# A change to a kernel

A Trainium2 kernel in Tile. Each change is traced through the code before it is run; then its result is given, and at the end why.

## The inputs

From the reference program:

~~~python
D_MODEL = 2048
BATCH = 1
SEQ = 512
DEPTH = 1
ATTN_WIDTH = D_MODEL // 2
HEAD_DIM_ATTN = 128
N_HEADS_ATTN = ATTN_WIDTH // HEAD_DIM_ATTN
DILATION_PATTERNS = ((128, 1), (512, 4), (2048, 16))
RET_WIDTH = D_MODEL // 2
N_HEADS_RET = 4
RET_V_DIM = RET_WIDTH // N_HEADS_RET
RET_QK_DIM = RET_V_DIM // 2
RET_CHUNK = 128
MIX_WIDTH = ATTN_WIDTH + RET_WIDTH
IN_SPLIT_SIZES = (ATTN_WIDTH, ATTN_WIDTH, ATTN_WIDTH, ATTN_WIDTH,
                  N_HEADS_RET * RET_QK_DIM, N_HEADS_RET * RET_QK_DIM, RET_WIDTH, RET_WIDTH)
IN_PROJ_WIDTH = sum(IN_SPLIT_SIZES)
IN_SPLIT_IDX = tuple(int(i) for i in np.cumsum(IN_SPLIT_SIZES)[:-1])
NORM_EPS = 1e-6
MASK_VALUE = -1e30
kernel_name = "hybrid_dilated_attn_retention_encoder"
_drawn_inputs = setup_inputs
def setup_inputs(seed: int = 0) -> dict:
    key = jax.random.key(seed)
    ks = jax.random.split(key, 10)
    f32 = jnp.float32
    x = jax.random.normal(ks[0], (BATCH, SEQ, D_MODEL), f32)
    c = jax.random.normal(ks[1], (BATCH, D_MODEL), f32)
    norm_gain = 1.0 + 0.02 * jax.random.normal(ks[2], (DEPTH, D_MODEL), f32)
    w_ada = 0.5 * D_MODEL ** -0.5 * jax.random.normal(ks[3], (DEPTH, D_MODEL, 3 * D_MODEL), f32)
    b_ada = 0.02 * jax.random.normal(ks[4], (DEPTH, 3 * D_MODEL), f32)
    w_in = D_MODEL ** -0.5 * jax.random.normal(ks[5], (DEPTH, D_MODEL, IN_PROJ_WIDTH), f32)
    w_out = MIX_WIDTH ** -0.5 * jax.random.normal(ks[6], (DEPTH, MIX_WIDTH, D_MODEL), f32)
    gamma = 1.0 - jnp.exp2(-5.0 - jnp.arange(N_HEADS_RET, dtype=f32))
    base_logit = jnp.log(gamma) - jnp.log1p(-gamma)
    ret_decay_logit_f = base_logit[None] + 0.1 * jax.random.normal(ks[7], (DEPTH, N_HEADS_RET), f32)
    ret_decay_logit_b = base_logit[None] + 0.1 * jax.random.normal(ks[8], (DEPTH, N_HEADS_RET), f32)
    final_gain = 1.0 + 0.02 * jax.random.normal(ks[9], (D_MODEL,), f32)
    return {"x": x, "c": c, "norm_gain": norm_gain, "w_ada": w_ada, "b_ada": b_ada,
            "w_in": w_in, "w_out": w_out, "ret_decay_logit_f": ret_decay_logit_f,
            "ret_decay_logit_b": ret_decay_logit_b, "final_gain": final_gain}
def setup_inputs(seed=0):
    import zlib
    import numpy as np
    out = dict(_drawn_inputs(seed))
    spreads = {}
    factors = {'norm_gain': 8.0, 'b_ada': 3.662, 'final_gain': 2.789}
    for name, (base, spread) in spreads.items():
        noise = np.random.default_rng([zlib.crc32(name.encode()), seed]).standard_normal(out[name].shape)
        drawn = base * np.exp(spread * noise) if base else spread * noise
        out[name] = __import__('jax').numpy.asarray(drawn.astype(out[name].dtype))
    for name, factor in factors.items():
        out[name] = (out[name] * factor).astype(out[name].dtype)
    return out
~~~

## The kernel

This version passes the check below. Parts that the changes do not touch are left out, as marked.

~~~python
import math
from contextlib import ExitStack
import concourse.bass as bass
import concourse.tile as tile
from concourse import mybir
from concourse.masks import make_identity
from concourse._compat import with_exitstack
F32 = mybir.dt.float32
F32R = mybir.dt.float32r
I32 = mybir.dt.int32
AF = mybir.ActivationFunctionType
ALU = mybir.AluOpType
AX = mybir.AxisListType
PSUM = bass.MemoryType.PSUM
P = 128
D = 2048
S = 512
NT = S // P
NK = D // P
HD = 128
N_HEADS_A = 8
RET_V = 256
EPS = 1e-6
SLOPES = [2.0 ** (-8.0 * (h + 1.0) / N_HEADS_A) for h in range(N_HEADS_A)]
SCALE = HD ** -0.5
MASK = -1e30
TW = 2 * S - P
OFF = S - P
OFF_QA, OFF_KA, OFF_VA, OFF_ZA = 0, 1024, 2048, 3072
OFF_QR, OFF_KR, OFF_VR, OFF_ZR = 4096, 4608, 5120, 6144
UC = 256
CHUNKS = [1, 2, 2, 3, 4, 4]
N_PERSIST = 2
MORE_AT, MORE = 2, 5
ADA_SPAN = 0.65
TAB_SPAN = 16
WARM = 4, 1, 1
FIRST_W = OFF_KA + UC
LAG = 3
LATE = 10, 23, 25, 27
ENDS = {1: (0.72, 0.86), 2: (0.68, 0.82)}
RAW, RAW1, WB, LOOK, LEAD, LEAD0, LEAD1, EB, YB = 3, 3, 3, 2, 4, 2, 8, 1, 22
LINE = 16
GR = 2
GATE_RATE = 0.9
N_FIRST = 13
AR = 3
@with_exitstack
def trunk_kernel(ctx, tc, x, c, norm_gain, w_ada, b_ada, w_in, w_out, dec_f, dec_b, final_gain, out):
    nc = tc.nc
    x2, o2 = x[0], out[0]
    wi, wo, wa = w_in[0], w_out[0], w_ada[0]
    const = ctx.enter_context(tc.tile_pool(name="const", bufs=1))
    wp = ctx.enter_context(tc.tile_pool(name="wp", bufs=2))
    psP = ctx.enter_context(tc.tile_pool(name="psP", bufs=4, space=PSUM))
    psA = ctx.enter_context(tc.tile_pool(name="psA", bufs=3, space=PSUM))
    psM = ctx.enter_context(tc.tile_pool(name="psM", bufs=1, space=PSUM))
    small = ctx.enter_context(tc.tile_pool(name="small", bufs=8))
    def bank(pool, nm):
        return pool.tile([P, 512], F32, tag="b", name=nm)
    turn = [0]
    def bank4(nm):
        turn[0] += 1
        return bank(psA if turn[0] % 4 else psM, nm)
    def f32(ap):
        return ap.bitcast(F32)
    early = {"on": True, "n": 0, "lead": LEAD0}
    def raw_tile():
        early["n"] += 1
        if early["on"] and early["n"] % 2 == 0:
            return aap.tile([P, 1024], F32, tag="raw1", name="raw1", bufs=RAW1)
        return wp.tile([P, 1024], F32, tag="raw", name="raw", bufs=RAW)
    def rsqrt_mean(dst, ss, inv_n, n):
        ms = small.tile([P, 4], F32, tag="ms", name="ms")
        nc.vector.tensor_scalar(ms[:, :n], ss, inv_n, EPS, op0=ALU.mult, op1=ALU.add)
        nc.gpsimd.tensor_tensor(dst, ms[:, :n], mhalf[:, :n], op=ALU.pow)
    def mm3(o, lh, ll, rh, rl, start, stop, swap=False):
        nc.tensor.matmul(o, lh, rh, start=start, stop=False, skip_group_check=True)
        for a, b in ((ll, rh), (lh, rl)) if swap else ((lh, rl), (ll, rh)):
            nc.tensor.matmul(o, a, b, start=False, stop=stop and b is (rl if swap else rh), skip_group_check=True)
    hp_scope = ExitStack()
    hp = hp_scope.enter_context(tc.tile_pool(name="hp", bufs=1, side="right"))
    hh = [hp.tile([P, S], F32R, name=f"hh{k}") for k in range(NK)]
    groups = [range(sum(CHUNKS[:i]), sum(CHUNKS[: i + 1])) for i in range(len(CHUNKS))]
    xt_tiles = {i: hp.tile([P, len(g), S], F32, tag=f"g{i}", name=f"xT{i}") for i, g in enumerate(groups) if i}
    xT = {k: xt_tiles[i][:, k - groups[i][0], :] for i in xt_tiles for k in groups[i]}
    hl = [None] * NK
    xn_scope = ExitStack()
    aap = xn_scope.enter_context(tc.tile_pool(name="aap", bufs=2, side="right"))
    x3_scope = ExitStack()
    x3p = x3_scope.enter_context(tc.tile_pool(name="x3p", bufs=1, side="right"))
    x_scope = ExitStack()
    xp = x_scope.enter_context(tc.tile_pool(name="xp", bufs=1, side="right"))
    c_row = xp.tile([NK, P], F32, name="c_row")
    bg_row = xp.tile([48, P], F32, name="bg_row")
    raw0 = [xp.tile([P, NK, P], F32, name=f"raw0{b}") for b in range(2)]
    xn = [(x3p if t == 3 else xp).tile([P, D], F32, name=f"xt{t}") for t in range(NT)]
    def load0(q, b, i):
        q.dma_start(
            raw0[b][:, i * 8 : (i + 1) * 8],
            wa[i * 8 * P : (i + 1) * 8 * P, b * D : b * D + P].rearrange("(a p) f -> p a f", p=P),
        )
    nc.gpsimd.dma_start(c_row, c.rearrange("b (k p) -> (b k) p", p=P))
    for q, t, a, b in ((nc.scalar, 0, 0, 1024), (nc.sync, 0, 1024, D), (nc.scalar, 1, 0, D), (nc.scalar, 2, 0, D)):
        q.dma_start(xn[t][:, a:b], x2[t * P : (t + 1) * P, a:b])
    for i in range(2):
        for b in range(2):
            load0(nc.sync, b, i)
    nc.sync.dma_start(xn[3], x2[3 * P : S, :])
    raw_w = raw_tile()
    nc.sync.dma_start(raw_w[:, : 2 * UC], wi[0:P, FIRST_W : FIRST_W + 2 * UC])
    ssx = const.tile([P, NT, 2], F32, name="ssx")
    rsx = const.tile([P, NT], F32, name="rsx")
    ident = const.tile([P, P], F32, name="ident")
    make_identity(nc, ident)
    ones = const.tile([P, P], F32, name="ones")
    nc.gpsimd.memset(ones, 1.0)
    ones_r = const.tile([P, 1], F32R, name="ones_r")
    mhalf = const.tile([P, 4], F32, name="mhalf")
    nc.gpsimd.memset(mhalf, -0.5)
    mln2 = const.tile([P, 1], F32, name="mln2")
    nc.gpsimd.memset(mln2, -math.log(2.0))
    nc.gpsimd.dma_start(bg_row[0:32, :], b_ada[:, 0 : 2 * D].rearrange("b (k p) -> (b k) p", p=P))
    nc.gpsimd.dma_start(bg_row[32:48, :], norm_gain.rearrange("b (k p) -> (b k) p", p=P))
    ct = const.tile([P, NK], F32, name="ct")
    ce = const.tile([P, NK], F32, name="ce")
    av = const.tile([P, NK], F32, name="av")
    sv = const.tile([P, NK], F32, name="sv")
    md = const.tile([P, 2 * NK], F32, name="md")
    pin = tc.keep_in_program_order
    marks = {}
    def after(ins, ref):
        tc.add_manual_dep(
            ins.ins,
            ref.ins.name,
            mybir.DependencyInfo(mybir.DependencyClass.NoSync, mybir.DependencyReason.DATA),
            reason="after",
        )
    def conv(src, n, at, pin_low=None):
        both = wp.tile([P, 1024 + 128], F32R, tag="w", name="w", bufs=WB)
        hi, lo = both[:, at : at + 512], both[:, at + 512 : at + 1024]
        dh, dl = hi[:, :n], lo[:, :n]
        if len(src.shape) == 3:
            dh = dh.rearrange("p (k f) -> p k f", k=src.shape[1])
            dl = dl.rearrange("p (k f) -> p k f", k=src.shape[1])
        c1 = nc.scalar.copy(dh, src)
        if pin_low is not None:
            pin_low.append(lambda: pin(nc.vector.tensor_tensor(dl, src, f32(dh), op=ALU.subtract)))
            pin(c1)
            return hi, lo
        c2 = nc.vector.tensor_tensor(dl, src, f32(dh), op=ALU.subtract)
        marks["prev"], marks["split"] = marks.get("split", c2), c2
        marks["conv"] = marks.get("conv", 0) + 1
        if marks["conv"] < 3:
            after(c1, marks["hh"])
            after(c2, marks["hl"])
        return hi, lo
    def make_h(k, nk, k_first):
        tmp = aap.tile([P, S], F32, tag="ht", name="ht", bufs=4)
        a, b = av[:, k : k + 1], sv[:, k : k + 1]
        ins = nc.scalar.activation(hh[k], xT[k], AF.Identity, scale=a, bias=b)
        if k_first == 1:
            marks["hh"] = ins
            nc.vector.tensor_scalar(tmp, xT[k], a, b, op0=ALU.mult, op1=ALU.add)
        else:
            nc.scalar.activation(tmp, xT[k], AF.Identity, scale=a, bias=b)
        tmps[k] = tmp
    def make_hl(k, nk, k_first):
        if k == k_first:
            i = [g[0] for g in groups].index(k)
            new = hp.tile([P, nk, S], F32R, tag=f"g{i}", name=f"hl{k}")
            for j in range(nk):
                hl[k + j] = new[:, j, :]
        nc.vector.tensor_tensor(hl[k], tmps[k], f32(hh[k]), op=ALU.subtract)
    tmps = {}
    def h_pieces(k0, nk):
        return [(lambda f=f, k=k: f(k, nk, k0)) for f in (make_h, make_hl) for k in range(k0, k0 + nk)]
    def ada_pieces(k0, nk, ends=None):
        n = nk * P
        acc = aap.tile([P, 2, 4 * P], F32, tag="aacc", name="aacc")
        npc = 2048 // (2 * n)
        raws = {}
        def load(kr):
            raw = aap.tile([P, 2048], F32, tag="araw", name="araw", bufs=AR)
            rv = raw[:, : npc * 2 * n].rearrange("p (a b f) -> p a b f", a=npc, b=2)
            src = wa[kr * P : (kr + npc) * P, 0 : 2 * D].rearrange(
                "(a p) (b f) -> p a b f", p=P, b=2
            )[:, :, :, k0 * P : k0 * P + n]
            for b in range(2):
                nc.sync.dma_start(rv[:, :, b], src[:, :, b])
            raws[kr] = rv
        def add(kr, only=None):
            rv = raws[kr]
            for a in range(npc) if only is None else [only]:
                if kr + a == 0:
                    first = nc.scalar.activation(acc[:, :, :n], rv[:, a], AF.Copy, scale=ct[:, 0:1])
                    if k0 in (1, 3):
                        after(first, marks["hh"])
                else:
                    ins = nc.vector.scalar_tensor_tensor(
                        acc[:, :, :n], rv[:, a], ct[:, kr + a : kr + a + 1], acc[:, :, :n],
                        op0=ALU.mult, op1=ALU.add,
                    )
                    if only is not None:
                        after(ins, marks["prev"])
                    if k0 in (1, 3) and kr + a == 1:
                        after(ins, marks["hl"])
        def sums():
            ks = slice(k0, k0 + nk)
            sl = slice(NK + k0, NK + k0 + nk)
            if k0 == 1:
                ps = bank(psM, "psm")
                for b in range(2):
                    for j in range(nk):
                        nc.tensor.matmul(
                            ps[:, b * nk + j : b * nk + j + 1], acc[:, b, j * P : (j + 1) * P], ones[:, 0:1],
                            start=b + j == 0, stop=b + j == nk, skip_group_check=True,
                        )
                nc.vector.tensor_tensor(sv[:, ks], ps[:, 0:nk], bg[:, ks], op=ALU.add)
                nc.vector.tensor_tensor(av[:, ks], ps[:, nk : 2 * nk], bg[:, sl], op=ALU.add)
                marks["hl"] = nc.vector.tensor_tensor(
                    av[:, ks], av[:, ks], bg[:, 32 + k0 : 32 + k0 + nk], op=ALU.mult
                )
                return
            for b in range(2):
                if b == 0 or nk > 2:
                    ps = bank(psM, "psm")
                    o = 0
                for j in range(nk):
                    cs = slice(o + j * P, o + (j + 1) * P)
                    nc.tensor.transpose(ps[:, cs], acc[:, b, j * P : (j + 1) * P], ident)
                for j in range(nk):
                    junk = aap.tile([P, P], F32, tag="junk", name="junk")
                    col = b * NK + k0 + j
                    cs = slice(o + j * P, o + (j + 1) * P)
                    nc.scalar.activation(junk, ps[:, cs], AF.Identity, accum_out=md[:, col : col + 1])
                o += nk * P
            nc.vector.tensor_tensor(sv[:, ks], md[:, ks], bg[:, ks], op=ALU.add)
            nc.vector.tensor_tensor(av[:, ks], md[:, sl], bg[:, sl], op=ALU.add)
            nc.vector.tensor_tensor(av[:, ks], av[:, ks], bg[:, 32 + k0 : 32 + k0 + nk], op=ALU.mult)
        krs = list(range(0, NK, npc))
        def row(r):
            add(krs[r // npc], r % npc)
            if r % npc == npc - 1 and r // npc + AR < len(krs):
                load(krs[r // npc + AR])
        if ends:
            n_items, rows_end, h_end = ends
            at = [i - 5 for i in range(AR)] + [r * rows_end * n_items / NK - 0.5 for r in range(NK)]
            fs = [lambda i=i: load(krs[i]) for i in range(AR)] + [lambda r=r: row(r) for r in range(NK)]
            hs = h_pieces(k0, nk)
            s = (rows_end + 0.04) * n_items
            at += [s] + [s + 0.3 + (h_end * n_items - s) * j / len(hs) for j in range(len(hs))]
            return list(zip(at, fs + [sums] + hs))
        def step(i):
            if i >= AR:
                add(krs[i - AR])
            if i < len(krs):
                load(krs[i])
        return (
            [(lambda i=i: step(i)) for i in range(len(krs) + AR)]
            + [sums]
            + h_pieces(k0, nk)
        )
    bg = const.tile([P, 48], F32, name="bg")
    def turn_rows():
        pin(nc.tensor.transpose(ps0[:, 64:112], bg_row, ident[0:48, 0:48]))
    def rows():
        pin(nc.vector.tensor_copy(bg, ps0[:, 64:112]))
        pin(nc.vector.tensor_scalar_add(bg[:, 16:32], bg[:, 16:32], 1.0))
    def silu_c_pe():
        pin(nc.tensor.transpose(ps0[:, 0:NK], c_row, ident[0:NK, 0:NK]))
    def silu_c():
        pin(nc.scalar.activation(ce, ps0[:, 0:NK], AF.Exp, scale=-1.0))
        pin(nc.vector.tensor_scalar_add(ce, ce, 1.0))
        pin(nc.vector.reciprocal(ce, ce))
        pin(nc.vector.tensor_tensor(ct, ps0[:, 0:NK], ce, op=ALU.mult))
    psa = bank(psA, "psa")
    psk = bank(psA, "psk")
    ps0 = bank(psA, "ps0")
    psk3 = bank(psM, "psk3")
    row0 = xp.tile([1, 2 * P], F32, name="row0")
    def sums0(b, i):
        for a in range(8 * i, 8 * i + 8):
            pin(
                nc.tensor.matmul(
                    psa[0:1, b * P : (b + 1) * P], ct[:, a : a + 1], raw0[b][:, a, :],
                    start=a + b == 0, stop=a == NK - 1, skip_group_check=True,
                )
            )
    def sums0_turned():
        pin(nc.scalar.copy(row0, psa[0:1, 0 : 2 * P]))
        for b in range(2):
            pin(nc.tensor.transpose(psa[:, 256 + b : 257 + b], row0[:, b * P : (b + 1) * P], ident[0:1, 0:1]))
    def shift_scale0():
        pin(nc.vector.tensor_tensor(sv[:, 0:1], psa[:, 256:257], bg[:, 0:1], op=ALU.add))
        pin(nc.vector.tensor_tensor(av[:, 0:1], psa[:, 257:258], bg[:, NK : NK + 1], op=ALU.add))
        pin(nc.vector.tensor_tensor(av[:, 0:1], av[:, 0:1], bg[:, 32:33], op=ALU.mult))
    def squares_a(t):
        sa = xp.tile([P, 1024], F32, tag="sqa", name="sqa")
        marks["sq"] = pin(nc.scalar.activation(sa, xn[t][:, 0:1024], AF.Square, accum_out=ssx[:, t, 0:1]))
    def squares(t):
        sd = aap.tile([P, 1024], F32, tag="aacc", name="sqd")
        v = xn[t][:, 1024:2048]
        pin(nc.vector.tensor_tensor_reduce(sd, v, v, 1.0 / D, EPS, ALU.mult, ALU.add, ssx[:, t, 1:2]))
    def factor(t):
        ms = small.tile([P, 1], F32, tag="ms1", name="ms1", bufs=2)
        pin(
            nc.vector.scalar_tensor_tensor(
                ms, ssx[:, t, 0:1], 1.0 / D, ssx[:, t, 1:2], op0=ALU.mult, op1=ALU.add
            )
        )
        nc.gpsimd.tensor_tensor(rsx[:, t : t + 1], ms, mhalf[:, 0:1], op=ALU.pow)
    def scaled(t, a, b):
        v = xn[t][:, a:b]
        marks["sc"] = pin(nc.vector.tensor_scalar_mul(v, v, rsx[:, t : t + 1]))
    psx = {}
    def k0_part(t):
        o = psk3[:, 0:P] if t == 3 else psk[:, t * P : (t + 1) * P]
        pin(nc.tensor.transpose(o, xn[t][:, 0:P], ident))
    BANKS = (1, 5), (5, 8), (8, 12), (12, 16)
    def turned(t, b, late=False):
        ps = psx[t, b] = bank(psM if late else psP, "psx")
        for k in range(*BANKS[b]):
            j = k - BANKS[b][0]
            ins = nc.tensor.transpose(ps[:, j * P : (j + 1) * P], xn[t][:, k * P : (k + 1) * P], ident)
            if not late:
                pin(ins)
    def evacuated(t, b, eng, late=False):
        k0, k1 = BANKS[b]
        for i, g in enumerate(groups):
            lo, hi = max(g[0], k0), min(g[-1] + 1, k1)
            if i and lo < hi:
                dst = xt_tiles[i][:, lo - g[0] : hi - g[0], t * P : (t + 1) * P]
                src = psx[t, b][:, (lo - k0) * P : (hi - k0) * P].rearrange("p (k f) -> p k f", k=hi - lo)
                marks[eng] = eng(dst, src)
                if not late:
                    pin(marks[eng])
    act, dve = nc.scalar.copy, nc.vector.tensor_copy
    hl[0] = hp.tile([P, 1, S], F32R, tag="g0", name="hl0")[:, 0, :]
    tmp0 = aap.tile([P, S], F32, tag="ht", name="ht", bufs=4)
    def h0_high(cols, src):
        marks["hh"] = pin(nc.scalar.activation(hh[0][:, cols], src, AF.Identity, scale=av[:, 0:1], bias=sv[:, 0:1]))
    def h0_sum(cols, src):
        pin(nc.vector.tensor_scalar(tmp0[:, cols], src, av[:, 0:1], sv[:, 0:1], op0=ALU.mult, op1=ALU.add))
    def h0_low(cols):
        marks["hl"] = pin(nc.vector.tensor_tensor(hl[0][:, cols], tmp0[:, cols], f32(hh[0][:, cols]), op=ALU.subtract))
    def warm(n, ps):
        for _ in range(n):
            o = ps[:, 128:512].rearrange("p (a f) -> p a f", a=3)
            pin(nc.tensor.matmul(o, ones, ident.unsqueeze(1).to_broadcast([P, 3, P]), start=True, stop=True))
    A, B = slice(0, 3 * P), slice(3 * P, S)
    warm(WARM[0], psk3)
    squares_a(0)
    squares(0)
    factor(0)
    silu_c_pe()
    scaled(0, 0, P)
    scaled(0, P, 1024)
    silu_c()
    warm(WARM[1], psk3)
    k0_part(0)
    turned(0, 0)
    turned(0, 1)
    scaled(0, 1024, D)
    turned(0, 2)
    turned(0, 3)
    evacuated(0, 0, act)
    evacuated(0, 1, act)
    for t in (1, 2):
        squares_a(t)
        squares(t)
        factor(t)
    warm(WARM[2], psk3)
    turn_rows()
    sums0(0, 0)
    evacuated(0, 2, act)
    evacuated(0, 3, act)
    for t in (1, 2):
        scaled(t, 0, P)
        scaled(t, P, 1024)
        k0_part(t)
        turned(t, 0)
        turned(t, 1)
        evacuated(t, 0, act)
        evacuated(t, 1, act)
        sums0(t % 2, t // 2)
    sums0(1, 1)
    scaled(1, 1024, D)
    scaled(2, 1024, D)
    rows()
    squares_a(3)
    squares(3)
    factor(3)
    turned(1, 2)
    sums0_turned()
    pinned = []
    first_w = conv(raw_w[:, : 2 * UC], 2 * UC, LINE, pinned)
    shift_scale0()
    turned(1, 3)
    turned(2, 2)
    scaled(3, 0, P)
    k0_part(3)
    h0_high(A, psk[:, A])
    h0_high(B, psk3[:, 0:P])
    turned(2, 3)
    pinned[0]()
    h0_sum(A, psk[:, A])
    h0_sum(B, psk3[:, 0:P])
    h0_low(A)
    h0_low(B)
    for t in (1, 2):
        evacuated(t, 2, act, t == 2)
        evacuated(t, 3, act, t == 2)
    scaled(3, P, 1024)
    def last_rows(b):
        if b == 1:
            v = xn[3][:, 1024:D]
            after(nc.vector.tensor_scalar_mul(v, v, rsx[:, 3:4]), marks["sc"])
        turned(3, b, True)
        evacuated(3, b, act, True)
    late = [lambda b=b: last_rows(b) for b in range(4)]
    x_scope.close()
    dlt = const.tile([P, TW], F32, name="dlt")
    lcn = const.tile([P, TW], F32, name="lcn")
    lg = const.tile([P, 8], F32, name="lg")
    nlg = const.tile([P, 8], F32, name="nlg")
    def table_pieces(scratch):
        V = nc.vector
        t2 = scratch[:, 0:TW]
        tf = scratch[:, TW : 2 * TW]
        ti = tf.bitcast(I32)
        def p0():
            nc.gpsimd.iota(ti, pattern=[[1, TW]], base=-OFF, channel_multiplier=-1)
            V.tensor_copy(dlt, ti)
            nc.scalar.activation(lcn, dlt, AF.Abs)
        def p1():
            V.tensor_single_scalar(t2, lcn, 256.0, op=ALU.is_le)
            V.tensor_single_scalar(lcn, lcn, 64.0, op=ALU.is_le)
        def p2():
            V.tensor_single_scalar(ti, ti, 15, op=ALU.bitwise_and)
            V.scalar_tensor_tensor(lcn, ti, 0.0, lcn, op0=ALU.is_equal, op1=ALU.add)
        def p3():
            V.tensor_single_scalar(ti, ti, 3, op=ALU.bitwise_and)
            V.scalar_tensor_tensor(t2, ti, 0.0, t2, op0=ALU.is_equal, op1=ALU.mult)
        def p4():
            V.tensor_tensor(lcn, lcn, t2, op=ALU.add)
            V.tensor_scalar(t2, lcn, 2.0, math.log(2.0), op0=ALU.is_equal, op1=ALU.mult)
        def p5():
            V.tensor_scalar(tf, lcn, 3.0, math.log(3.0), op0=ALU.is_equal, op1=ALU.mult)
            V.tensor_tensor(t2, t2, tf, op=ALU.add)
        def p6():
            V.tensor_scalar(tf, lcn, 0.0, MASK, op0=ALU.is_equal, op1=ALU.mult)
            V.tensor_tensor(lcn, t2, tf, op=ALU.add)
        def p7():
# ... lines 455 to 457 left out
            e8 = small.tile([P, 8], F32, tag="e8", name="e8", bufs=1)
            z8 = small.tile([P, 8], F32, tag="z8", name="z8", bufs=1)
            q8 = small.tile([P, 8], F32, tag="q8", name="q8", bufs=1)
# ... lines 461 to 475 left out
    gap = ctx.enter_context(tc.tile_pool(name="gap", bufs=1))
    gap.tile([P, 24], F32, name="gap")
    yp = ctx.enter_context(tc.tile_pool(name="yp", bufs=YB))
    ytiles = [None] * NK
    def y_new(k):
        ytiles[k] = yp.tile([P, S], F32, tag="y", name=f"y{k}")
        return ytiles[k]
# ... lines 483 to 486 left out
    def shared_conv(ats, c0s, k0, nk):
# ... lines 488 to 490 left out
        def ld():
            if k0 == 0 and lo_c == FIRST_W:
                assert m == 2
            elif "raw" not in st:
                raw = raw_tile()
                rv = raw[:, : nk * m * UC].rearrange("p (k f) -> p k f", k=nk)
                nc.sync.dma_start(
                    rv,
                    wi[k0 * P : (k0 + nk) * P, lo_c : lo_c + m * UC].rearrange("(k p) f -> p k f", p=P),
                )
                st["raw"] = rv
        def cv(j):
            off = (c0s[j] - lo_c) // UC
            if nk == 1:
                if k0 == 0 and lo_c == FIRST_W:
                    st[0] = first_w
                if off // 2 not in st:
                    a, b = off // 2 * 512, min(off // 2 * 512 + 512, m * UC)
                    st[off // 2] = conv(st["raw"][:, 0, a:b], b - a, ats[j])
                w = st[off // 2]
                o = off % 2 * UC
                return w[0][:, o : o + UC], w[1][:, o : o + UC]
            return conv(st["raw"][:, :, off * UC : (off + 1) * UC], nk * UC, ats[j])
        return [(ld, lambda j=j: cv(j)) for j in range(m)]
    def run_queue():
        while queue:
            f = queue.pop(0)
            if f is None:
                return
            f()
# ... lines 521 to 536 left out
    def flush_one():
        item, wt = pending.pop(0)
        item["mm"](wt)
        if not hold_queue:
            run_queue()
    def flush():
        while loaded or pending:
            feed(None)
    def unit_items(mode, c0, k0, nk, pss, start, stop, post, cvf=None, leave=False):
# ... lines 546 to 550 left out
            def ld(a=a):
                m = min(4, nk - a)
                raw = raw_tile()
                nc.sync.dma_start(
                    raw[:, : m * UC].rearrange("p (k f) -> p k f", k=m),
                    wi[(k0 + a) * P : (k0 + a + m) * P, c0 : c0 + UC].rearrange(
                        "(k p) f -> p k f", p=P
                    ),
                )
                hold["raw", a] = raw
            def cv(a=a, kk=kk):
                raw = hold["raw", a // 4 * 4]
                at = 0 if leave and a + 2 >= nk else place[mode]
                return conv(raw[:, (a % 4) * UC : (a % 4 + len(kk)) * UC], len(kk) * UC, at)
# ... lines 565 to 593 left out
    def split(hi, lo, src, scale=1.0):
        nc.scalar.activation(hi, src, AF.Copy, scale=scale)
        if scale == 1.0:
            nc.vector.tensor_tensor(lo, src, f32(hi), op=ALU.subtract)
        else:
            nc.vector.scalar_tensor_tensor(lo, src, scale, f32(hi), op0=ALU.mult, op1=ALU.subtract)
    def ev_split(key, scale, g):
        def ev(srcs):
            for i in range(2):
                h = pools["w"].tile([P, 512], F32R, tag=f"{key}h{i}", name=f"{key}h{i}", bufs=1)
                l = pools["w"].tile([P, 512], F32R, tag=f"{key}l{i}", name=f"{key}l{i}", bufs=1)
                split(h, l, srcs[i], scale)
                cur[f"{key}h{i}", g], cur[f"{key}l{i}", g] = h, l
        return ev
    spare = {}
    def ev_v(g, alt=False):
        def ev(srcs):
            if alt:
                if "v" not in spare:
                    spare["v"] = [yp.tile([P, 512], F32R, tag="y", name=f"vx{i}") for i in range(4)]
                h, l = spare["v"][:2], spare["v"][2:]
            else:
                h = [pools["w"].tile([P, 512], F32R, tag=f"vh{i}", name=f"vh{i}", bufs=1) for i in range(2)]
                l = [pools["w"].tile([P, 512], F32R, tag=f"vl{i}", name=f"vl{i}", bufs=1) for i in range(2)]
            for i in range(2):
                split(h[i], l[i], srcs[i])
            cur["vh", g], cur["vl", g] = h, l
        return ev
    def vpart(v, j, es=slice(0, UC)):
        return v[j // 2][:, j % 2 * UC : (j % 2 + 1) * UC][:, es]
    def ev_z(g, alt=False):
        def ev(srcs):
            if alt and "g" not in spare:
                spare["g"] = [yp.tile([P, 512], F32, tag="y", name=f"gx{i}") for i in range(2)]
            for i in range(2):
                if alt:
                    s = spare["g"][i]
                else:
                    s = pools["w"].tile([P, 512], F32, tag=f"g{i}", name=f"g{i}", bufs=1)
                e = pools["w"].tile([P, 512], F32, tag="e", name="e", bufs=EB)
# ... lines 634 to 640 left out
    def pair_units(g):
        return {
            "q": ("T", OFF_QA + g * UC, ev_split("q", SCALE, g)),
            "k": ("T", OFF_KA + g * UC, ev_split("k", 1.0, g)),
            "v": ("N", OFF_VA + g * UC, ev_v(g)),
            "z": ("T", OFF_ZA + g * UC, ev_z(g)),
        }
    def attention(hd, i2):
        st = {}
        def begin():
            for n in ("qh", "ql", "kh", "kl", "g"):
                st[n] = cur[f"{n}{i2}", hd // 2]
            st["vh"], st["vl"] = cur["vh", hd // 2], cur["vl", hd // 2]
            wk = pools["w"]
            ad = wk.tile([P, TW], F32, tag="tab", name="ad", bufs=1)
            nc.scalar.activation(ad, dlt, AF.Abs, scale=SLOPES[hd])
            nc.vector.tensor_tensor(ad, lcn, ad, op=ALU.subtract)
            st["ad"] = ad
            st["pth"] = wk.tile([P, NT, S], F32R, tag="pth", name="pth", bufs=1)
            st["ptl"] = wk.tile([P, NT, S], F32R, tag="ptl", name="ptl", bufs=1)
        def scores(tiles):
            wk = pools["w"]
            pts = []
            for i in tiles:
# ... lines 665 to 667 left out
                pt = wk.tile([P, S], F32, tag="p", name="pt", bufs=2)
                nm = small.tile([P, 1], F32, tag="nm", name="nm")
                den = small.tile([P, 1], F32, tag="den", name="den")
# ... lines 671 to 679 left out
        def trans():
            for i, (pt, den) in st["p"]:
                qs = slice(i * P, (i + 1) * P)
                tp_ = bank4("tp")
                for j in range(NT):
                    nc.tensor.transpose(tp_[:, j * P : (j + 1) * P], pt[:, j * P : (j + 1) * P], ident)
                tv = tp_.rearrange("p (j t) -> p j t", j=NT)
                nc.scalar.copy(st["pth"][:, :, qs], tv)
                nc.vector.tensor_tensor(
                    st["ptl"][:, :, qs], tv, f32(st["pth"][:, :, qs]), op=ALU.subtract
                )
        def pv():
            op = bank4("op")
            es = slice(i2 * P, (i2 + 1) * P)
            for j in range(NT):
                mm3(
                    op, vpart(st["vh"], j, es), vpart(st["vl"], j, es),
                    st["pth"][:, j, :], st["ptl"][:, j, :], j == 0, j == NT - 1,
                )
            nc.vector.tensor_tensor(y_new(hd), op, st["g"], op=ALU.mult)
        return [
            begin, lambda: scores((0, 1)), None, None, trans, lambda: scores((2, 3)), None, None,
            trans, None, None, pv, None,
        ]
    def retention(r, i2):
        st = {}
        def begin():
# ... lines 707 to 710 left out
            dt = wk.tile([P, TW], F32, tag="tab", name="dt", bufs=1)
# ... lines 712 to 718 left out
            st["pth"] = wk.tile([P, NT, S], F32R, tag="pth", name="pth", bufs=1)
            st["ptl"] = wk.tile([P, NT, S], F32R, tag="ptl", name="ptl", bufs=1)
            st["ss"] = small.tile([P, 4], F32, tag="ss", name="ss")
            st["ops"] = []
        def scores(tiles):
            wk = pools["w"]
            for j in tiles:
                js = slice(j * P, (j + 1) * P)
                sp = bank4("sp")
                mm3(sp, st["kh"][:, js], st["kl"][:, js], st["qh"], st["ql"], True, True)
                pt = wk.tile([P, S], F32, tag="p", name="pt", bufs=2)
                nc.vector.tensor_tensor(pt, sp, st["dt"][:, OFF - P * j : OFF - P * j + S], op=ALU.mult)
                nc.scalar.copy(st["pth"][:, j, :], pt)
                nc.vector.tensor_tensor(st["ptl"][:, j, :], pt, f32(st["pth"][:, j, :]), op=ALU.subtract)
        def pv(b):
# ... lines 734 to 743 left out
            for i in (2 * b, 2 * b + 1):
                o = op[:, (i % 2) * RET_V : (i % 2 + 1) * RET_V]
                sc = pools["w"].tile([P, RET_V], F32, tag="yn", name="sc", bufs=2)
                nc.scalar.activation(sc, o, AF.Square, accum_out=st["ss"][:, i : i + 1])
            if b == 1:
                st["rs"] = small.tile([P, 4], F32, tag="rs", name="rs")
                rsqrt_mean(st["rs"], st["ss"], 1.0 / RET_V, 4)
        def fin():
            tps = [bank4("tp") for _ in range(2)]
            for i in range(NT):
                o = st["ops"][i // 2][:, (i % 2) * RET_V : (i % 2 + 1) * RET_V]
                gsrc = cur[f"g{i // 2}", 20 + r][:, (i % 2) * RET_V : (i % 2 + 1) * RET_V]
                yn = pools["w"].tile([P, RET_V], F32, tag="yn", name="yn", bufs=2)
                nc.vector.scalar_tensor_tensor(
                    yn, o, st["rs"][:, i : i + 1], gsrc, op0=ALU.mult, op1=ALU.mult
                )
                for f in range(2):
                    nc.tensor.transpose(
                        tps[f][:, i * P : (i + 1) * P], yn[:, f * P : (f + 1) * P], ident
                    )
            for f in range(2):
                y = y_new(8 + 2 * r + f)
                if f:
                    nc.scalar.copy(y, tps[f])
                else:
                    nc.vector.tensor_copy(y, tps[f])
        first = [
            begin, lambda: scores((0, 1)), None, lambda: scores((2, 3)), None, None,
            lambda: pv(0), None, lambda: pv(1), None,
        ]
        return first, [fin, None]
    def heads(g):
        return attention(2 * g, 0) + attention(2 * g + 1, 1)
    pu = [pair_units(g) for g in range(4)]
    ph1 = [pu[g][n] for g in range(4) for n in "qkvz"][:N_FIRST]
    NU = len(ph1)
    persist = [[bank(psP, "pp") for _ in range(2)] for u in range(N_PERSIST)]
    accs = {}
    apart = []
    begun = set()
    keep_now = {}
    GROUPS = [[0], [1]] + [list(range(i, NU, 4)) for i in (2, 3, 4, 5)]
    ORDER = [u for g in GROUPS for u in g]
    for u in range(N_PERSIST, NU):
        accs[u] = [yp.tile([P, 512], F32, tag="y", name=f"acc{u}_{i}") for i in range(2)]
    wk_scope = ExitStack()
    k0 = 0
    agenda = {}
    fed = 0
    for at, f in zip(LATE, late):
        agenda.setdefault(at, []).append(f)
    def plan(fs, start, span):
        for i, f in enumerate(fs):
            agenda.setdefault(start + (i * span) // len(fs), []).append(f)
    def open_more():
        x3_scope.close()
        pools["more"] = xn_scope.enter_context(tc.tile_pool(name="more", bufs=1, side="right"))
    agenda.setdefault(LATE[-1] + 1, []).append(open_more)
    more = {}
    def add_more(u, i):
        after(nc.vector.tensor_tensor(accs[u][i], accs[u][i], more[u, i], op=ALU.add), marks["split"])
    def open_wk():
        xn_scope.close()
        pools["w"] = wk_scope.enter_context(tc.tile_pool(name="wk", bufs=1))
        pools["dec"] = pools["w"].tile([P, 104], F32, name="dec")[:, 0:8]
        tabs = pools["w"].tile([P, NT * S], F32, tag="pth", name="tabs", bufs=1)
        plan(table_pieces(tabs), fed + 1, TAB_SPAN)
    def feed_next(item):
        nonlocal fed
        feed(item)
        fed += 1
        for f in agenda.pop(fed - 1, ()):
            f()
    for ci, nk in enumerate(CHUNKS):
        lastc = ci == len(CHUNKS) - 1
        early["on"] = ci < len(CHUNKS) - 2
        items = []
        order = ORDER
        if (len(CHUNKS) - 1 - ci) % 2:
            order = order[::-1]
        if lastc:
            order = list(range(NU))
        leaving = {u for u, v in zip(order, order[1:]) if ph1[u][0] == "T" and ph1[v][0] == "N"}
        cvs = {}
        if nk <= 2:
            for g in GROUPS:
                per = 4 // nk
                for i in range(0, len(g), per):
                    part = g[i : i + per]
                    for u, f in zip(part, shared_conv(
                        [0 if u in leaving else place[ph1[u][0]] for u in part], [ph1[u][1] for u in part], k0, nk
                    )):
                        cvs[u] = f
        loose = [u for u in order if u >= N_PERSIST]
        kept, keep_now = keep_now, {} if lastc else {loose[-1]: None}
        if ci == MORE_AT:
            apart = [(u, i) for u in loose[1:-1:3] for i in range(2)][:MORE]
        if ci == MORE_AT + 2:
            plan([(lambda u=u, i=i: add_more(u, i)) for u, i in apart], fed + 1, 12)
        for u in order:
            mode, c0, ev = ph1[u]
            def post(ps, u=u, ev=ev, lastc=lastc, keep_now=keep_now, away=apart if ci == MORE_AT else ()):
                if u in keep_now:
                    keep_now[u] = ps
                    return
                if u >= N_PERSIST:
                    for i in range(2):
                        if (u, i) in away:
                            more[u, i] = pools["more"].tile([P, 512], F32, name=f"more{u}_{i}")
                            nc.scalar.copy(more[u, i], ps[i])
                        elif u not in begun:
                            nc.scalar.copy(accs[u][i], ps[i])
                        else:
                            nc.vector.tensor_tensor(accs[u][i], accs[u][i], ps[i], op=ALU.add)
                    begun.add(u)
                if lastc:
                    src = accs[u] if u >= N_PERSIST else ps
                    if u < 4:
                        ev(src)
                    else:
                        queue.append(lambda: ev(src))
                    if u % 4 == 3:
                        queue.extend(heads(u // 4))
            if u < N_PERSIST:
                pss = lambda u=u: persist[u]
                start, stop = ci == 0, lastc
            elif u in kept:
                pss = lambda u=u, kept=kept: kept[u]
                start, stop = False, u not in keep_now
            else:
                pss = lambda: [bank(psA, "pw") for _ in range(2)]
                start, stop = True, u not in keep_now
            items += unit_items(mode, c0, k0, nk, pss, start, stop, post, cvs.get(u), u in leaving)
        if not lastc:
            n2 = CHUNKS[ci + 1]
            nxt = []
            ends = ENDS.get(ci)
            for i in range(0, n2, 4):
                nxt += ada_pieces(k0 + nk + i, min(4, n2 - i), ends and (len(items), *ends))
            before_last = ci == len(CHUNKS) - 2
            span = int(len(items) * ADA_SPAN) if before_last else len(items)
            if ends:
                for at, f in nxt:
                    agenda.setdefault(fed + LEAD1 + LOOK + math.floor(at), []).append(f)
            else:
                plan(nxt, fed + LAG, span)
            if before_last:
                agenda.setdefault(fed + LAG + span, []).append(open_wk)
        if ci == 0:
            for it in items:
                it["load"]()
        else:
            early["lead"] = LEAD1
        for it in items:
            feed_next(it)
        k0 += nk
    def gate_pieces(h):
        st = {}
        gs = slice(2 * D + h * 512, 2 * D + (h + 1) * 512)
        def load(kr):
            raws[h * NK + kr] = pools["w"].tile([P, 512], F32, tag="graw", name="graw", bufs=GR)
            nc.sync.dma_start(raws[h * NK + kr], wa[kr * P : (kr + 1) * P, gs])
        def add(kr):
            raw = raws[h * NK + kr]
            if kr == 0:
                st["acc"] = pools["w"].tile([P, 512], F32, tag="gacc", name="gacc", bufs=1)
                ins = nc.vector.tensor_scalar_mul(st["acc"], raw, ct[:, 0:1])
            else:
                ins = nc.vector.scalar_tensor_tensor(
                    st["acc"], raw, ct[:, kr : kr + 1], st["acc"], op0=ALU.mult, op1=ALU.add
                )
            after(ins, marks["split"])
        def parts():
            st["parts"] = conv(st["acc"], 512, LINE)
        def total():
            row = pools["w"].tile([1, 512], F32, tag="grow", name="grow", bufs=1)
            nc.sync.dma_start(row, b_ada[0:1, gs])
            ps = bank4("psg")[0:1, :]
            for i in range(2):
                nc.tensor.matmul(ps, ones_r, st["parts"][i], start=i == 0, stop=i == 1)
            nc.vector.tensor_tensor(row, row, ps, op=ALU.add)
            nc.sync.dma_start(grow_d[0:1, h * 512 : (h + 1) * 512], row)
        return load, add, parts, total
    dramp = ctx.enter_context(tc.tile_pool(name="dramp", bufs=1, space=bass.MemoryType.DRAM))
    grow_d = dramp.tile([1, D], F32, name="grow_d")
    nc.scalar.copy(ones_r, ones[:, 0:1])
    raws = {}
    gate = []
    gp = [gate_pieces(h) for h in range(4)]
    for n in range(4 * NK + GR):
        def step(n=n):
            if n >= GR:
                gp[(n - GR) // NK][1]((n - GR) % NK)
            if n < 4 * NK:
                gp[n // NK][0](n % NK)
# ... lines 939 to 943 left out
    def some_gate(due):
        gcount[0] += 1
        while gate and (due is None or gcount[0] * GATE_RATE >= n_gate - len(gate)):
            f = gate.pop(0)
            if f is not None:
                f()
            if due is not None:
                break
    held = []
    def whole(mode, c0, post, leave):
        def pss():
            while len(held) > 1:
                f = queue.pop(0)
                if f is not None:
                    f()
            held.append(c0)
            return [bank(psP, "pp") for _ in range(2)]
        for it in unit_items(mode, c0, 0, NK, pss, True, True, post, leave=leave):
            feed_next(it)
            if c0 >= OFF_QR:
                some_gate(True)
    def run_unit(unit, after=(), leave=False):
        mode, c0, ev = unit
        def post(ps):
            def evac():
                ev(ps)
                held.pop(0)
            queue.append(evac)
            queue.extend(after)
        whole(mode, c0, post, leave)
# ... lines 974 to 999 left out
            def ld(kk=kk):
                raw = raw_tile()
                nc.sync.dma_start(
                    raw.rearrange("p (k f) -> p k f", k=per),
                    wo[kk[0] * P : (kk[0] + per) * P, c0 : c0 + n].rearrange("(k p) f -> p k f", p=P),
                )
                hold["raw", kk[0]] = raw
            def cv(kk=kk):
                raw = hold["raw", kk[0] // per * per]
                return conv(raw[:, (kk[0] % per) * n : (kk[0] % per) * n + 512], 512, LINE if n == 512 or kk[0] == 0 else 0)
# ... lines 1010 to 1026 left out
    def post_g(dg, outs):
        for t in range(NT):
            queue.extend([lambda t=t: finish(t, dg * 512, 512, outs[t], dg), None])
    def ysplit(k):
        nc.scalar.copy(yh[k], ytiles[k])
        nc.vector.tensor_tensor(yl[k], ytiles[k], f32(yh[k]), op=ALU.subtract)
    some_gate(None)
    g0 = out_items(0, 512, lambda: [(bank(psP, "po"), True) for _ in range(NT)], lambda o: post_g(0, o))
    nf = LEAD + LOOK
    for n, it in enumerate(g0[:nf]):
# ... lines 1037 to 1042 left out
    opA = ctx.enter_context(tc.tile_pool(name="opA", bufs=1, side="right"))
    for k in range(NK):
        hi = opA.tile([P, S], F32R, name=f"yh{k}")
        lo = opA.tile([P, S], F32R, name=f"yl{k}")
# ... lines 1047 to 1052 left out
    def first(wt):
        mm_first(wt)
        yh[0], yl[0] = y0
# ... lines 1056 to 1069 left out
    opB = ctx.enter_context(tc.tile_pool(name="opB", bufs=1))
    res = []
    for t in range(NT):
        res.append(opB.tile([P, D], F32, name=f"res{t}"))
    fbc = opB.tile([P, D], F32, name="fbc")
    gbc = opB.tile([P, D], F32, name="gbc")
    ssf = opB.tile([P, NT, 5], F32, name="ssf")
    sst = opB.tile([P, NT], F32, name="sst")
    rsf = opB.tile([P, NT], F32, name="rsf")
    def gate_row(s):
        nc.sync.dma_start(gbc[:, s], grow_d[0:1, s].to_broadcast([P, s.stop - s.start]))
    def columns(g):
        cs = slice(g * 512, (g + 1) * 512)
        gs = slice(g * 512, 1792 if g == 3 else (g + 1) * 512)
        fg = final_gain.rearrange("(a d) -> a d", a=1)
        return (
            [lambda: gate_row(gs)]
            + [lambda t=t: nc.sync.dma_start(res[t][:, cs], x2[t * P : (t + 1) * P, cs]) for t in range(NT)]
            + [lambda: nc.sync.dma_start(fbc[:, cs], fg[0:1, cs].to_broadcast([P, 512]))]
        )
    def finish(t, c0, n, ps, slot):
        cs = slice(c0, c0 + n)
        tmp = opB.tile([P, 512], F32, tag="otmp", name="otmp", bufs=2)
        if slot < 4:
            nc.vector.tensor_tensor(tmp[:, :n], ps, gbc[:, cs], op=ALU.mult)
            ps = tmp[:, :n]
        nc.vector.tensor_tensor(res[t][:, cs], res[t][:, cs], ps, op=ALU.add)
        ss = ssf[:, t, slot : slot + 1]
        if slot < 4:
            nc.scalar.activation(tmp[:, :n], res[t][:, cs], AF.Square, accum_out=ss)
        else:
            nc.vector.tensor_tensor_reduce(
                tmp[:, :n], res[t][:, cs], res[t][:, cs], 1.0, 0.0, ALU.mult, ALU.add, ss
            )
        if slot == 3:
            nc.vector.reduce_sum(sst[:, t : t + 1], ssf[:, t, 0:4], axis=AX.X)
            nc.vector.tensor_scalar(sst[:, t : t + 1], sst[:, t : t + 1], 1.0 / D, EPS, op0=ALU.mult, op1=ALU.add)
        if slot == 4:
            ms = small.tile([P, 4], F32, tag="ms", name="ms")
# ... lines 1109 to 1113 left out
    def store(t):
        cuts = (0, 256, 640, 1024, 1408, 1728, D)
        for i in range(6):
            v = res[t][:, cuts[i] : cuts[i + 1]]
            if i in (1, 4):
                nc.scalar.activation(v, v, AF.Copy, scale=rsf[:, t : t + 1])
            else:
                nc.vector.tensor_scalar_mul(v, v, rsf[:, t : t + 1])
            (nc.scalar if i == 4 else nc.sync).dma_start(o2[t * P : (t + 1) * P, cuts[i] : cuts[i + 1]], v)
    def run_items(items, side):
        done = 0
        for n, it in enumerate(items):
            feed(it)
            upto = min(len(side), (len(side) * (n + 1) + len(items) - 1) // len(items))
            for f in side[done:upto]:
                f()
            done = upto
    side = [lambda k=k: ysplit(k) for k in [*range(ny, NK), 0]] + columns(0)
    def last_load(k, i):
        if i == 0:
# ... lines 1134 to 1139 left out
        raw = hold_ll["raw"]
        hi = yp.tile([P, 512], F32R, tag="y", name="lhi")
        lo = yp.tile([P, 512], F32R, tag="y", name="llo")
# ... lines 1143 to 1150 left out
    hold_ll = {}
    ll = [lambda k=k, i=i: last_load(k, i) for k in range(0, NK, 4) for i in range(2)]
    sides = [side, columns(1) + columns(2) + [lambda: gate_row(slice(1792, D))], ll[:5] + columns(3), ll[5:]]
    run_items(g0[nf:], sides[0])
    for dg in (1, 2):
        own = (lambda nm: bank(psP, nm)) if dg == 2 else bank4
        run_items(
            out_items(
                dg * 512, 512, lambda own=own: [(own("po"), True) for _ in range(NT)],
                lambda o, dg=dg: post_g(dg, o),
            ),
            sides[dg],
        )
    def halves():
        b = [bank4("po") for _ in range(2)]
        return [(b[t // 2][:, (t % 2) * 256 : (t % 2 + 1) * 256], t % 2 == 0) for t in range(NT)]
    def post3(outs):
        for t in range(NT):
            queue.extend([lambda t=t: finish(t, 1536, 256, outs[t], 3), None])
    run_items(out_items(1536, 256, halves, post3), sides[3])
    flush()
# ... lines 1172 to 1181 left out
_INS = ["x", "c", "norm_gain", "w_ada", "b_ada", "w_in", "w_out",
        "ret_decay_logit_f", "ret_decay_logit_b", "final_gain"]
def kernel(**inputs):
# ... lines 1185 to 1191 left out
    for name in _INS:
        a = _np.ascontiguousarray(inputs[name])
        arrays[f"in_{name}_dram"] = a
        args.append(nc.dram_tensor(f"in_{name}_dram", a.shape, _mybir.dt.from_np(a.dtype), kind="ExternalInput").ap())
    args.append(nc.dram_tensor("out_0_dram", (1, S, D), F32, kind="ExternalOutput").ap())
# ... lines 1197 to 1201 left out
~~~

## The check

Each version is built for the chip and then run in the instruction-level simulator with its race detector on. The run must end, and the outputs must be finite and agree with the reference within bounds. A version can fail by a data race, a semaphore race, a deadlock, NaN or inf, wrong values, a read of memory that it has not written, or a refusal by the build. The simulator fills memory that was never written with NaN and refuses most reads of bytes that still belong to an earlier tile. Tile gives a tile its slot at its first write; tiles of one tag take their slots in the order in which the code first writes them, while other ready work may be reordered; a deadlock over slots is found when the kernel is built. The race detector takes semaphore waits and drains, with what follows from them, as order. Queue order serves between TensorE's matmuls and transposes, except in the row-tile case below; on another engine it does not order a compute instruction's write after an earlier compute instruction's read, whatever the distance. It also counts as data races, when nothing orders them, two engines on one PSUM bank and 32-partition quadrant, reads included; two matmuls from different row tiles of one tiling mode into one bank and quadrant; and two Pool instructions in which different Q7 cores both read or both write the same 16 partitions, the cores being counted from each operand's start partition. A wait on an engine's compute instruction covers its earlier compute instructions. Most reads of SBUF or PSUM bytes last written under another tensor's name are refused, padding included.

## Change 1, to the kernel above

~~~diff
--- before.py
+++ after.py
@@ -31,7 +31,7 @@
 UC = 256
 CHUNKS = [1, 2, 2, 3, 4, 4]
 N_PERSIST = 2
-MORE_AT, MORE = 2, 5
+MORE_AT, MORE = 2, 7
 ADA_SPAN = 0.65
 TAB_SPAN = 16
 WARM = 4, 1, 1
@@ -156,7 +156,7 @@
             after(c2, marks["hl"])
         return hi, lo
     def make_h(k, nk, k_first):
-        tmp = aap.tile([P, S], F32, tag="ht", name="ht", bufs=4)
+        tmp = aap.tile([P, S], F32, tag="ht", name="ht", bufs=2)
         a, b = av[:, k : k + 1], sv[:, k : k + 1]
         ins = nc.scalar.activation(hh[k], xT[k], AF.Identity, scale=a, bias=b)
         if k_first == 1:
@@ -174,7 +174,8 @@
         nc.vector.tensor_tensor(hl[k], tmps[k], f32(hh[k]), op=ALU.subtract)
     tmps = {}
     def h_pieces(k0, nk):
-        return [(lambda f=f, k=k: f(k, nk, k0)) for f in (make_h, make_hl) for k in range(k0, k0 + nk)]
+        order = [(f, k0 + j - d) for j in range(nk + 1) for f, d in ((make_h, 0), (make_hl, 1)) if 0 <= j - d < nk]
+        return [(lambda f=f, k=k: f(k, nk, k0)) for f, k in order]
     def ada_pieces(k0, nk, ends=None):
         n = nk * P
         acc = aap.tile([P, 2, 4 * P], F32, tag="aacc", name="aacc")
@@ -337,7 +338,7 @@
                     pin(marks[eng])
     act, dve = nc.scalar.copy, nc.vector.tensor_copy
     hl[0] = hp.tile([P, 1, S], F32R, tag="g0", name="hl0")[:, 0, :]
-    tmp0 = aap.tile([P, S], F32, tag="ht", name="ht", bufs=4)
+    tmp0 = aap.tile([P, S], F32, tag="ht", name="ht", bufs=2)
     def h0_high(cols, src):
         marks["hh"] = pin(nc.scalar.activation(hh[0][:, cols], src, AF.Identity, scale=av[:, 0:1], bias=sv[:, 0:1]))
     def h0_sum(cols, src):
@@ -837,9 +838,9 @@
         loose = [u for u in order if u >= N_PERSIST]
         kept, keep_now = keep_now, {} if lastc else {loose[-1]: None}
         if ci == MORE_AT:
-            apart = [(u, i) for u in loose[1:-1:3] for i in range(2)][:MORE]
+            apart = [(u, 0) for u in loose[1 : 1 + MORE]]
         if ci == MORE_AT + 2:
-            plan([(lambda u=u, i=i: add_more(u, i)) for u, i in apart], fed + 1, 12)
+            plan([(lambda u=u, i=i: add_more(u, i)) for u, i in apart], fed + 1, 4 * MORE)
         for u in order:
             mode, c0, ev = ph1[u]
             def post(ps, u=u, ev=ev, lastc=lastc, keep_now=keep_now, away=apart if ci == MORE_AT else ()):
~~~

### Trace

1. The diff, hunk by hunk.
   - `MORE` goes from 5 to 7. It sets the number of `more{u}_{i}` tiles ([P, 512] F32, 2 KiB per partition) in pool `more`.
   - `make_h` takes `tmp` with tag `ht`, and its `bufs` goes from 4 to 2 (2 KiB a slot, pool `aap`).
   - `h_pieces` goes from all `make_h` then all `make_hl` to an interleaved order. This touches tags `ht` and `g{i}`.
   - `tmp0` has the same tag `ht`, with 2 slots.
   - `apart` now holds half 0 of seven units, in place of both halves of some units.
   - The `add_more` span goes from 12 to `4 * MORE` = 28 agenda positions.

2. Space. `more` grows by 2 × 2 KiB = 4 KiB, and `ht` shrinks by 2 × 2 KiB = 4 KiB. Both are on the right side: `more` opens after `x3_scope.close()`, above `aap`. The peak with `more` open is therefore unchanged, and every earlier peak drops by 4 KiB. Space is not the problem.

3. The new `apart`. `N_FIRST` = 13 gives `GROUPS` = [0], [1], [2,6,10], [3,7,11], [4,8,12], [5,9]. At ci = 2, (5−2) % 2 = 1, so the order is reversed: 9,5,12,8,4,11,7,3,10,6,2,1,0. `loose` is 9,5,12,8,4,11,7,3,10,6,2, and `loose[1:8]` is 5,12,8,4,11,7,3. The kept unit is `loose[-1]` = 2, which is outside the slice. Is half 1 of these units already begun, so that adding is right? At ci = 0 every loose unit but 2 runs its `post` with `nc.scalar.copy(accs[u][i], ps[i])`, so all seven are in `begun`. Half 0 goes to `more[u, 0]` and is added once later. The sums come out the same, and nothing is lost or doubled.

4. The order from `h_pieces`. The list runs j over 0..nk and takes `make_h` at k0+j and `make_hl` at k0+j−1.
   - nk = 2, k0 = 1: h1, h2, hl1, hl2. This is the old order exactly, and k0 = 3 gives the same.
   - nk = 3, k0 = 5: h5, h6, hl5, h7, hl6, hl7.
   - nk = 4, k0 = 8: h8, h9, hl8, h10, hl9, h11, hl10, hl11. k0 = 12 has the same form.
   From nk = 3 on, a `make_h` follows the first `make_hl`.

5. Is the `hl` tile's memory free at the first `make_hl`? `make_hl(k_first)` runs `new = hp.tile([P, nk, S], F32R, tag=f"g{i}", ...)`. Pool `hp` has `bufs=1`, and `xT{i}` carries the same tag `g{i}`. So `hl5` takes the only slot of g3, which holds `xT3` (k = 5, 6, 7). The slot goes to `hl5` at its first write, `nc.vector.tensor_tensor(hl[k], tmps[k], f32(hh[k]), ...)` for k = 5. That write needs the release of `xT3`, and a release depends on every accessor of the tile. The accessors include both reads of `xT[7]` in `make_h(7)`. Written order alone need not block this, since other ready work may be moved ahead. The question is whether `make_h(7)` can become ready without `make_hl(5)`.

6. `make_h(7)` has two ScalarE instructions. The first, `activation(hh[k], xT[k], ...)`, writes a persistent `hh` tile and reads `xT`, so nothing stops it. The second, for k_first = 5, is `nc.scalar.activation(tmp, xT[k], ...)`. It also reads `xT3` and makes the first write of a new `ht` tile.

7. Slots of `ht`, now two, in order of first write: `tmp0`, tmp1, tmp2, tmp3, tmp4, tmp5, tmp6, tmp7.
   - tmp0 is last read in `h0_low(B)`.
   - tmp1 and tmp2 take their slots, and both are freed by hl1 and hl2. tmp3 and tmp4 go the same way with hl3 and hl4.
   - tmp5 and tmp6 take the two slots.
   - tmp7 needs tmp5 or tmp6 released. The reader of tmp5 is `make_hl(5)`, and the reader of tmp6 is `make_hl(6)`.

8. Following the chain to its end:
   - `make_hl(5)` writes `hl5`, which waits for slot g3, so for the release of `xT3`.
   - The release of `xT3` waits for the second activation of `make_h(7)`.
   - That activation waits for an `ht` slot, so for the release of tmp5 or tmp6.
   - tmp5 is released by `make_hl(5)`. tmp6 is released by `make_hl(6)`, which writes the same `hl5` tile and so needs the same g3 slot.
   Both ways out return to the start. This is a cycle, and reordering does not open it because no member is ready.

9. Would either edit alone do this? With `bufs=4`, tmp7 would find a slot: `make_h(7)` could move ahead, `xT3` would be released and `hl5` placed. With the old order and 2 slots, tmp7 would wait for `make_hl(5)`, which waits for `xT3`, and the cycle would be there too. So the slot count is the cause, and the interleave does not cure it for nk ≥ 3. A group of two never needs a third `ht` tile, so k0 = 1 and 3 get through. The k0 = 8 group has the same cycle with tmp10.

10. The add span. At ci = 4 (`MORE_AT + 2`, also `before_last`) the additions sit at fed+1+4i: +1, +5, ..., +21, +25. `unit_items` is partly left out. If it makes two items per unit at nk = 4, there are 26 items and `span` = int(26 × 0.65) = 16. `open_wk` then lands at fed + 3 + 16 = +19 and runs `xn_scope.close()`, which closes pool `more`. The additions at +21 and +25 would read `more` tiles after their pool has closed. The old span of 12 ended at +1+9 = +10. This may be a second fault, on the printed lines. Whether it shows as a refused read or as another wait depends on unseen builder behaviour.

11. Other operands. `add_more` still runs on VectorE with SBUF tiles. The copy `nc.scalar.copy(more[u, i], ps[i])` reads PSUM on ScalarE into fp32 SBUF, which is legal. No new PSUM bank is used, and the waits are generated by the framework.

12. Weighing. The cycle over g3 and `ht` at k0 = 5 rests on printed lines and holds on every schedule. It is found while slots are given out at build, before anything is simulated. The late read of `more` belongs to a later chunk and its form is uncertain. The forecast is a deadlock over slots, reported by the build.

Verdict before the run: it deadlocks (chance of passing: 3 in 100).

### Result

The version deadlocked.

~~~text
DeadlockException: Deadlock detected!
Tile hl5_1324 (needed by I-1325, InstTensorTensor from kernel.py::174) is waiting for a slot of tag 'g3' of pool 'hp' (bufs=1); all of that tag's slots are held by xT3_94.
Tile ht_1326 (needed by I-1328, InstActivation from kernel.py::166) is waiting for a slot of tag 'ht' (without tag= or offset=, a tile's tag is its name) of pool 'aap' (bufs=2); all of that tag's slots are held by ht_1284, ht_1287.
Tile w_1395 (needed by I-1396, InstTensorCopy from kernel.py::146) is waiting for a slot of tag 'w' (without tag= or offset=, a tile's tag is its name) of pool 'wp' (bufs=3); all of that tag's slots are held by w_1333, w_1353, w_1375.
Tile raw1_1437 (needed by I-1438, InstDMACopy from kernel.py::555) is waiting for a slot of tag 'raw1' (without tag= or offset=, a tile's tag is its name) of pool 'aap' (bufs=3); all of that tag's slots are held by raw1_1118, raw1_1228, raw1_1373.
Tile raw_1485 (needed by I-1486, InstDMACopy from kernel.py::555) is waiting for a slot of tag 'raw' (without tag= or offset=, a tile's tag is its name) of pool 'wp' (bufs=3); all of that tag's slots are held by raw_1167, raw_1331, raw_1404.
If the tiles on a line above must be live at the same time, raise bufs= for their tag or give some of them another tag.
  line 1198, in kernel: with _tile.TileContext(nc) as tc:
~~~

## Trying a fix

Steps 5 to 8 found this cycle: `hl5_1324` waits for `g3`, held by `xT3_94`; `ht_1326` waits for `ht`, held by `ht_1284` and `ht_1287`. A repair has to free `xT` one block at a time, so that two slots serve. Step 10's late additions get a span ending before `open_wk`.

~~~diff
--- before.py
+++ after.py
@@ -83,6 +83,5 @@
     hh = [hp.tile([P, S], F32R, name=f"hh{k}") for k in range(NK)]
     groups = [range(sum(CHUNKS[:i]), sum(CHUNKS[: i + 1])) for i in range(len(CHUNKS))]
-    xt_tiles = {i: hp.tile([P, len(g), S], F32, tag=f"g{i}", name=f"xT{i}") for i, g in enumerate(groups) if i}
-    xT = {k: xt_tiles[i][:, k - groups[i][0], :] for i in xt_tiles for k in groups[i]}
+    xT = {k: hp.tile([P, S], F32, tag=f"x{k}", name=f"xT{k}") for k in range(1, NK)}
     hl = [None] * NK
     xn_scope = ExitStack()
@@ -167,9 +166,5 @@
         tmps[k] = tmp
     def make_hl(k, nk, k_first):
-        if k == k_first:
-            i = [g[0] for g in groups].index(k)
-            new = hp.tile([P, nk, S], F32R, tag=f"g{i}", name=f"hl{k}")
-            for j in range(nk):
-                hl[k + j] = new[:, j, :]
+        hl[k] = hp.tile([P, S], F32R, tag=f"x{k}", name=f"hl{k}")
         nc.vector.tensor_tensor(hl[k], tmps[k], f32(hh[k]), op=ALU.subtract)
     tmps = {}
@@ -329,12 +324,10 @@
     def evacuated(t, b, eng, late=False):
         k0, k1 = BANKS[b]
-        for i, g in enumerate(groups):
-            lo, hi = max(g[0], k0), min(g[-1] + 1, k1)
-            if i and lo < hi:
-                dst = xt_tiles[i][:, lo - g[0] : hi - g[0], t * P : (t + 1) * P]
-                src = psx[t, b][:, (lo - k0) * P : (hi - k0) * P].rearrange("p (k f) -> p k f", k=hi - lo)
-                marks[eng] = eng(dst, src)
-                if not late:
-                    pin(marks[eng])
+        for k in range(k0, k1):
+            dst = xT[k][:, t * P : (t + 1) * P]
+            src = psx[t, b][:, (k - k0) * P : (k - k0 + 1) * P]
+            marks[eng] = eng(dst, src)
+            if not late:
+                pin(marks[eng])
     act, dve = nc.scalar.copy, nc.vector.tensor_copy
     hl[0] = hp.tile([P, 1, S], F32R, tag="g0", name="hl0")[:, 0, :]
@@ -841,5 +834,5 @@
             apart = [(u, 0) for u in loose[1 : 1 + MORE]]
         if ci == MORE_AT + 2:
-            plan([(lambda u=u, i=i: add_more(u, i)) for u, i in apart], fed + 1, 4 * MORE)
+            plan([(lambda u=u, i=i: add_more(u, i)) for u, i in apart], fed + 1, 2 * MORE)
         for u in order:
             mode, c0, ev = ph1[u]
~~~

`hl5` now needs only the release of `xT5`, whose two `make_h(5)` reads need no later `ht` slot; `make_hl(5)` then frees a slot for `make_h(7)`. Groups of four advance likewise. Fifteen 2 KiB blocks keep the space total. The additions end at +13, before the likely `open_wk` at +19. The new risks are a left-out use of `xt_tiles`, the added evacuation instructions, and another cycle that the first one hid. Passing is the likelier outcome. Chance of passing: 82 in 100.

The patched version passed the check.

The run confirms that the cycle is gone with seven `more` tiles, two `ht` slots and the interleave kept; the patched version was not run on a chip. The patch cures the fault. It gives up grouped evacuations and half of the 28-position span. "has to free `xT` one block at a time" is too strict: by the printed lines, four `ht` slots would also open the cycle, and with two slots so would `g{i}` tiles of at most two blocks. Neither was run. The shorter span guesses at left-out `unit_items` lines.

## Why change 1 failed

The deciding rule comes from the code and the message: while a group's low halves share one tile in the `g{i}` slot, every tmp of the group must be writable before the first low half takes that slot. In the kernel before the change, `bufs=4` covered the largest group. With one `x{k}` slot per block, a low half waits only for its own block's reads, so two `ht` slots serve.

On a chip. The build stops while the instructions are being ordered, so no program exists and nothing reaches a chip.

The trace in hindsight. The forecast of the trace was right: a deadlock over slots, reported by the build. Step 8 decided it, with steps 5 to 7.

Step 10's second fault is not shown by any run. The build stopped on the cycle first, and the patched version moved the additions to +1, +3, ..., +13, so their old positions were never tested alone. The count of 26 items rests on the partly left-out `unit_items`. Step 12 repeats the doubt.

Step 9's two variants are not run.

To carry over. When a tag's slots are cut, count how many of its tiles must be written before the first one can be released, for the largest group, and include any reader whose output takes the slot of a tile that the pending writers still read. Interleaving the calls does not help when that output needs the whole input tile released.
